# A change to a kernel

A Trainium2 kernel in Tile for eight cores. Each change is traced through the code before it is run; then its result is given, and at the end why.

## The inputs

From the reference program:

~~~python
D_MODEL = 2048
BATCH = 1
SEQ = 512
DEPTH = 1
GRID_W = 64
MIX_WIDTH = D_MODEL
MLA_HEADS = 8
MLA_NOPE = 128
MLA_ROPE = 64
MLA_V = 128
MLA_Q_RANK = 512
MLA_KV_RANK = 256
ROPE_THETA = 10000.0
NA_HEADS = 8
NA_HEAD_DIM = 128
NA_ROWS_MAX = 8
NA_COLS = 16
D_FF = 4 * D_MODEL
Q_BLOCK = 128
NORM_EPS = 1e-6
MLA_WIDTH = MLA_HEADS * MLA_V
NA_WIDTH = NA_HEADS * NA_HEAD_DIM
MLA_QK = MLA_NOPE + MLA_ROPE
IN_COLS = MLA_Q_RANK + MLA_KV_RANK + MLA_ROPE + 3 * NA_WIDTH
kernel_name = "hybrid_mla_natten_sqrelu_block"
_drawn_inputs = setup_float32
def setup_float32(seed: int = 0) -> dict:
    key = jax.random.key(0)
    ks = jax.random.split(key, 20)
    f32 = jnp.float32
    def nrm(k, shape, scale):
        return jax.random.normal(k, shape, f32) * scale
    def gain(k, n):
        return 1.0 + 0.02 * jax.random.normal(k, (DEPTH, n), f32)
    return {
        "x": jax.random.normal(ks[0], (BATCH, SEQ, D_MODEL), f32),
        "attn_norm_g": gain(ks[1], D_MODEL),
        "w_in": nrm(ks[2], (DEPTH, D_MODEL, IN_COLS), D_MODEL ** -0.5),
        "q_norm_g": gain(ks[3], MLA_Q_RANK),
        "w_uq": nrm(ks[4], (DEPTH, MLA_Q_RANK, MLA_HEADS * MLA_QK), MLA_Q_RANK ** -0.5),
        "kv_norm_g": gain(ks[5], MLA_KV_RANK),
        "w_ukv": nrm(ks[6], (DEPTH, MLA_KV_RANK, MLA_HEADS * (MLA_NOPE + MLA_V)), MLA_KV_RANK ** -0.5),
        "na_rpb": nrm(ks[7], (DEPTH, NA_HEADS, 2 * NA_ROWS_MAX - 1, 2 * NA_COLS - 1), 0.5),
        "mla_out_norm_g": gain(ks[8], MLA_WIDTH),
        "na_out_norm_g": gain(ks[9], NA_WIDTH),
        "w_out": nrm(ks[10], (DEPTH, MIX_WIDTH, D_MODEL), MIX_WIDTH ** -0.5),
        "mlp_norm_g": gain(ks[11], D_MODEL),
        "w_ff1": nrm(ks[12], (DEPTH, D_MODEL, D_FF), D_MODEL ** -0.5),
        "w_ff2": nrm(ks[13], (DEPTH, D_FF, D_MODEL), (1.5 * D_FF) ** -0.5),
        "final_norm_g": 1.0 + 0.02 * jax.random.normal(ks[14], (D_MODEL,), f32),
    }
def setup_float32(seed=0):
    import zlib
    import numpy as np
    out = dict(_drawn_inputs(seed))
    spreads = {}
    factors = {'q_norm_g': 5.861,
     'kv_norm_g': 3.314,
     'mla_out_norm_g': 5.713,
     'na_out_norm_g': 5.424,
     'mlp_norm_g': 4.31,
     'final_norm_g': 2.8}
    for name, (base, spread) in spreads.items():
        noise = np.random.default_rng([zlib.crc32(name.encode()), seed]).standard_normal(out[name].shape)
        drawn = base * np.exp(spread * noise) if base else spread * noise
        out[name] = __import__('jax').numpy.asarray(drawn.astype(out[name].dtype))
    for name, factor in factors.items():
        out[name] = (out[name] * factor).astype(out[name].dtype)
    return out
def setup_inputs():
    return {k: jnp.asarray(v).astype(jnp.bfloat16) for k, v in setup_float32(0).items()}
~~~

## The kernel

This version passes the check below. Parts that the changes do not touch are left out, as marked.

~~~python
import numpy as np
import ml_dtypes
import concourse.bass as bass
from concourse import mybir
BF = mybir.dt.bfloat16
F32 = mybir.dt.float32
ACT = mybir.ActivationFunctionType
ALU = mybir.AluOpType
AX = mybir.AxisListType
ALL = ("core_a", "core_b", "hbm")
EPS = 1e-6
NEG = -1e30
# ... lines 13 to 24 left out
def _constants():
    bf = ml_dtypes.bfloat16
    p = np.arange(128)
    ident = np.eye(128)
    flip = ((p[:, None] // 64 == p[None, :] // 64) & (p[:, None] % 64 + p[None, :] % 64 == 63)) * 1.0
    half = 32
    inv = 10000.0 ** (-np.arange(half, dtype=np.float64) / half)
    ang = inv[:, None] * np.arange(512)[None, :]
    cos64 = np.concatenate([np.cos(ang)] * 2, 0)
    sin64 = np.concatenate([np.sin(ang)] * 2, 0)
    cs = np.concatenate([cos64, sin64], 0)
    cos2 = np.concatenate([cos64, cos64], 0)
    sin2 = np.concatenate([sin64, sin64], 0)
    dup = np.zeros((128, 128))
    rot = np.zeros((128, 128))
    for m in range(128):
        k = m % 64
        dup[k, m] = 1.0
        if k < 32:
            rot[32 + k, m] = -1.0
        else:
            rot[k - 32, m] = 1.0
    u = p % 64
    c = 63 - u
    start = np.clip(c - 8, 0, 48)
    cp = np.arange(64)
    inw = (cp[None, :] >= start[:, None]) & (cp[None, :] < start[:, None] + 16)
    m01 = inw * 1.0
    mneg = np.where(inw, 0.0, NEG)
    sel = np.zeros((128, 64))
    for q in range(128):
# ... lines 56 to 70 stand in the diff
    out = outs[0]
    ident_np, pack_np = _constants()
# ... lines 73 to 81 stand in the diff
    from contextlib import ExitStack
    def after(dma, other):
        tc.add_manual_dep(
            dma.ins, other.ins.name, mybir.DependencyInfo(mybir.DependencyClass.Sync, mybir.DependencyReason.DATA), reason="turn"
        )
    with ExitStack() as es:
        per = es.enter_context(tc.sbuf_pool(name="per", bufs=1))
        work = es.enter_context(tc.sbuf_pool(name="work", bufs=2))
        psA = es.enter_context(tc.psum_pool(name="psA", bufs=1))
        psS = es.enter_context(tc.psum_pool(name="psS", bufs=3))
        psT = es.enter_context(tc.psum_pool(name="psT", bufs=1))
        es.enter_context(tc.manual_schedule())
        arena = es.enter_context(tc.sbuf_pool(name="arena", bufs=1))
        def at(kb, shape, dt, name):
            return arena.tile(shape, dt, name=name, tag=name, offset=kb * 1024)
# ... lines 97 to 101 left out
        def turn():
            turns[0] ^= 1
            return tpp[:, turns[0], :]
        ident = per.tile([128, 128], BF, name="ident")
        pack = per.tile([128, NPK], BF, name="pack")
        off = 0
        pk = {}
        for n, wd in PACK:
            pk[n] = pack[:, off : off + wd]
            off += wd
        warm = at(40, [128, 512], BF, "warm")
        nc.vector.memset(warm[:], 0.0)
        ones = per.tile([128, 128], BF, name="ones")
        nc.vector.memset(ones[:], 1.0)
        eps = per.tile([128, 1], F32, name="eps")
# ... lines 117 to 128 stand in the diff
        x2r = [per.tile([128, 8, 64], BF, name=f"x2r{h}") for h in range(2)]
        xss_all = per.tile([128, 8, 4], F32, name="xss_all")
# ... lines 131 to 137 stand in the diff
        T2 = per.tile([128, 14, 64], BF, name="T2")
        T2r = per.tile([128, 468], BF, name="T2r")
# ... lines 140 to 146 stand in the diff
            nc.scalar.activation(dst, src, ACT.Ln, bias=eps[:] if bias is None else bias, scale=1.0 / n)
# ... lines 148 to 164 stand in the diff
        nc.gpsimd.memset(rp[:], 0.0)
        nc.gpsimd.dma_start(out=rp[:, 48 : 48 + 465], in_=ins["na_rpb"][0, 0].rearrange("a b -> (a b)").rearrange("(o f) -> o f", o=1))
        nc.gpsimd.dma_start(out=rpb_d[:, :], in_=rp[:])
        def load_in(dst, col, lo, hi):
            return nc.sync.dma_start(
# ... lines 170 to 212 stand in the diff
                inc = cc.remote_dma_broadcast_einops(dst[:], src, remote_sem=sem, repeat=pat)
            else:
                inc = cc.remote_dma_broadcast_einops(dst[:], src, remote_sem=sem, rearrange=rearrange)
# ... lines 216 to 230 stand in the diff
            if gate is not None:
                after(d, gate)
            if len(seq) >= depth:
# ... lines 234 to 240 stand in the diff
        for r2_ in range(2):
            base = rpb_d[:, :]
            src = bass.AP(tensor=base.tensor, offset=(1 - r2_) * 31, ap=[[1, 64], [1, 468]])
# ... lines 244 to 257 stand in the diff
        qT = per.tile([128, 512], BF, name="qT")
        kT = per.tile([128, 512], BF, name="kT")
        nv = per.tile([128, 4, 128], BF, name="nv")
        qacc = psA.tile([128, 512], F32, name="qacc", tag="A1")
# ... lines 262 to 365 stand in the diff
            nc.vector.tensor_reduce(nm[:], sps[:], AX.X, ALU.max, negate=True)
            P = work.tile([128, 512], BF, name="P", bufs=3)
            sm = work.tile([128, 1], F32, name="sm", bufs=4)
            if scale is None:
                nc.scalar.activation(P[:], sps[:], ACT.Exp, bias=nm[:], accum_out=sm[:])
            else:
                nc.vector.tensor_tensor(nm[:], nm[:], scale, ALU.mult)
                nc.scalar.activation(P[:], sps[:], ACT.Exp, bias=nm[:], scale=scale, accum_out=sm[:])
            Pt[key] = (P, sm)
        def S_m(i):
            sps = psS.tile([128, 512], F32, name="sps", tag="S")
            nc.tensor.matmul(sps[:], qn[:, i * 128 : (i + 1) * 128], kn[:], start=True, stop=False)
            nc.tensor.matmul(sps[:], qr[:, i * 128 : (i + 1) * 128], krope[:], start=False, stop=True)
            softmax(sps, ("m", i), scale=rq[:, 0, i : i + 1])
        def S_n(i):
            sps = psS.tile([128, 512], F32, name="sps", tag="S")
            nc.tensor.matmul(sps[:], pk["flip"], T2[:, 6 - 2 * i : 14 - 2 * i, :].rearrange("p a b -> p (a b)"), start=True, stop=False)
            nc.tensor.matmul(sps[:], qT[:, i * 128 : (i + 1) * 128], kT[:], start=False, stop=True)
            softmax(sps, ("n", i))
        def B(kind, i):
            P, sm = Pt[kind, i]
            rs = work.tile([128, 1], F32, name="rs")
            nc.vector.reciprocal(rs[:], sm[:])
            nc.vector.tensor_scalar(P[:], P[:], rs[:], None, ALU.mult)
        def Tr(kind, i):
            P, sm = Pt.pop((kind, i))
            PT = PTm if kind == "m" else PTn
            tp = turn()
            for k in range(4):
                nc.tensor.transpose(tp[:, k * 128 : (k + 1) * 128], P[:, k * 128 : (k + 1) * 128], ident[:])
            nc.scalar.copy(PT[:, :, i * 128 : (i + 1) * 128], tp.rearrange("p (k q) -> p k q", k=4))
        sqs = {}
        def PV(kind, h, tag):
            v, PT, g, dst = (mv, PTm, gT[:, 24:25], a_all[h]) if kind == "m" else (nv, PTn, gT[:, 25:26], n_all[h])
            ops = psA.tile([128, 256], F32, name=f"{kind}ps", tag=tag)
            for k in range(4):
                nc.tensor.matmul(ops[:], v[:, k, :], PT[:, k, h * 256 : h * 256 + 256], start=k == 0, stop=k == 3)
            oT = per.tile([128, 256], BF, name=f"{kind}T{h}")
            nc.vector.tensor_scalar(oT[:], ops[:], g, None, ALU.mult)
            sq = per.tile([128, 256], BF, name=f"{kind}sq{h}")
            nc.scalar.activation(sq[:], ops[:], ACT.Square)
            sqs[kind, h] = sq
            return bcast(dst, oT[:])
        def Row(kind, h):
            dst = (ass_all if kind == "m" else nss_all)[h]
            sps = psS.tile([128, 256], F32, name="sps", tag="S")
            nc.tensor.matmul(sps[0:1, :], ones[:, 0:1], sqs[kind, h][:], start=True, stop=True)
            row = per.tile([1, 256], BF, name=f"{kind}row{h}")
            nc.vector.tensor_copy(row[:], sps[0:1, :])
            bcast(dst, row[:], "R p f -> S (R p) f")
        def vproj(lo, hi):
            for k in range(lo, hi):
                for t in range(4):
                    nc.tensor.matmul(vacc[:, t * 128 : (t + 1) * 128], xT[:, k, t * 128 : (t + 1) * 128], wqkv[2][:, k, :], start=(k == 0 and t == 0), stop=(k == 15 and t == 3), skip_group_check=True)
        def row_rms(rows, name):
            bps = psS.tile([128, 256], F32, name="sps", tag="S")
            nc.tensor.matmul(bps[:], ones[0:8, :], rows[:], start=True, stop=True)
            r = per.tile([128, 256], F32, name=name)
            inv_rms(r[:], bps[:], 1024)
            return r
        def wide(r):
            return r[:].unsqueeze(1).broadcast_to([128, 2, 256])
        def out_a(h, tag):
            psa = psA.tile([128, 2, 256], F32, name="psa", tag=tag)
            for m in range(2):
                for k in range(8):
                    nc.tensor.matmul(psa[:, m, :], wo[:, k, m * 128 : (m + 1) * 128], a_all[h][:, k, :], start=k == 0, stop=k == 7)
            return psa
        def base_x(h, psa, rab):
            t1 = work.tile([128, 2, 256], F32, name="t1")
            nc.vector.tensor_tensor(t1[:], psa[:], wide(rab), ALU.mult)
            b_ = at(40 + 2 * h, [128, 2, 256], F32, f"bx{h}")
            nc.vector.tensor_tensor(b_[:], t1[:], xTo[:, :, h * 256 : (h + 1) * 256], ALU.add)
            g_ = at(44 + 2 * h, [128, 2, 256], F32, f"gx{h}")
            for m in range(2):
                nc.scalar.activation(g_[:, m, :], b_[:, m, :], ACT.Copy, scale=gT[:, 26 + m : 27 + m])
            return b_, g_
        def norm_n(h):
            rnb = row_rms(nss_all[h], f"rnb{h}")
            rng = at(36 + 2 * h, [128, 2, 256], F32, f"rng{h}")
            for m in range(2):
                nc.vector.tensor_scalar(rng[:, m, :], rnb[:], gT[:, 26 + m : 27 + m], None, ALU.mult)
            return rnb, rng
        def out_n(h, tags, rng):
# ... lines 450 to 452 left out
            for m in range(2):
                ps = psA.tile([128, 256], F32, name="psn", tag=tags[m])
                for k in range(8):
                    nc.tensor.matmul(ps[:], wo[:, 8 + k, m * 128 : (m + 1) * 128], n_all[h][:, k, :], start=k == 0, stop=k == 7)
                t2 = work.tile([128, 256], F32, name="t2")
                nc.vector.tensor_tensor(t2[:], ps[:], rng[:, m, :], ALU.mult)
                nc.vector.tensor_tensor(x2g[:, m, :], t2[:], gx[h][:, m, :], ALU.add)
                sent.append(bcast(x2T[h][m], x2g[:, m, :]))
                psn.append(ps)
            return psn, sent[1]
        x2qs = []
        x2bs = []
        def own_x2(h, psn, rnb):
            t1 = work.tile([128, 2, 256], F32, name="t1")
            for m in range(2):
                nc.vector.tensor_tensor(t1[:, m, :], psn[m][:], rnb[:], ALU.mult)
            x2b = per.tile([128, 8, 2, 2, 16], BF, name=f"x2b{h}")
            x2q = per.tile([128, 2, 256], BF, name=f"x2q{h}")
            r4 = lambda ap: ap.rearrange("p (t s j) -> p t s j", t=2, s=8)
            for m in range(2):
                ov = x2b[:, :, m, :, :].rearrange("p s t j -> p t s j")
                nc.vector.tensor_tensor(ov, r4(t1[:, m, :]), r4(bx[h][:, m, :]), ALU.add)
                nc.scalar.activation(r4(x2q[:, m, :]), ov, ACT.Square)
# ... lines 476 to 511 stand in the diff
        Tr("n", 0)
        vproj(11, 13)
        B("n", 1)
        S_n(3)
# ... lines 516 to 523 stand in the diff
        PV("n", 0, "A0")
        Tr("n", 3)
        psa0 = out_a(0, "A1")
        Row("n", 0)
        PV("n", 1, "A3")
        rab1 = row_rms(ass_all[1], "rab1")
        psa1 = out_a(1, "A2")
        load_w1(1)
        bx[0], gx[0] = base_x(0, psa0, rab0)
        Row("n", 1)
        rnb0, rng0 = norm_n(0)
        psn0, x2_sent0 = out_n(0, ("A0", "A3"), rng0)
        bx[1], gx[1] = base_x(1, psa1, rab1)
        rnb1, rng1 = norm_n(1)
        psn1, x2_sent1 = out_n(1, ("A1", "A2"), rng1)
# ... lines 539 to 542 left out
        for h in range(2):
            bcast(x2r[h], x2bs[h][:].rearrange("p s m t j -> p s (m t j)"), rearrange="R p S f -> S p R f")
        w2 = at(0, [128, 8, 2048], BF, "w2")
        w23 = ins["w_ff2"][0].rearrange("(k p) e -> p k e", p=128)
# ... lines 547 to 549 left out
        hT = at(32, [128, 8, 512], BF, "hT")
        recv = [at(48 + 4 * t, [128, 2048], BF, f"recv{t}") for t in range(4)]
        fin = [at(64 + 4 * t, [128, 8, 256], BF, f"fin{t}") for t in range(4)]
        ff = 2
        def bank(shape):
            nonlocal ff
            ff += 1
            return psA.tile(shape, F32, name="ffp", tag=f"A{ff % 4}")
        for h in range(2):
            for g in range(2):
                if g == 0 and h == 0:
                    pss = [psS.tile([128, 256], F32, name="ffs", tag="S") for _ in range(3)]
                    pss += [psA.tile([128, 256], F32, name="ffp", tag="A0")]
                else:
                    pss = [bank([128, 256]) for _ in range(4)]
                order = [(q, m) for m in range(2) for q in range(4)] if h == 0 and g == 0 else [(q, m) for q in range(4) for m in range(2)]
                for q, m in order:
# ... lines 567 to 573 stand in the diff
                        nc.vector.tensor_tensor(hT[:, mt, h * 256 : (h + 1) * 256], rl[:], rl[:], ALU.mult)
                if h == 0 and g == 0:
                    xsp = psS.tile([128, 4], F32, name="xsp", tag="S")
                    for t in range(4):
                        for m in range(2):
                            nc.tensor.matmul(xsp[:, t : t + 1], x2qs[t // 2][:, m, (t % 2) * 128 : (t % 2) * 128 + 128], ones[:, 0:1], start=m == 0, stop=m == 1)
                    xss = per.tile([128, 4], F32, name="xss")
                    nc.vector.tensor_copy(xss[:], xsp[:])
                    bcast(xss_all, xss[:])
                    c1.__exit__(None, None, None)
        r2 = per.tile([128, 4], F32, name="r2")
        nc.vector.tensor_reduce(r2[:], xss_all[:].rearrange("p r t -> p t r"), AX.X, ALU.add)
        nc.vector.tensor_scalar(r2[:], r2[:], 1.0 / 2048, EPS, ALU.mult, ALU.add)
        nc.vector.reciprocal(r2[:], r2[:])
        x2o = []
        for h in range(2):
            o_ = per.tile([128, 8, 4, 32], BF, name=f"x2o{h}")
            nc.gpsimd.memset(o_[:], 0.0)
            for par in range(2):
                nc.gpsimd.tensor_copy(
                    o_[:, par::2, :, par * 16 : par * 16 + 16],
                    x2r[h][:, par::2, :].rearrange("p r (q j) -> p r q j", j=16),
                )
            x2o.append(o_)
        c2 = tc.collective(replica_groups=G, shared_outs=[r[:] for r in recv] + [f[:] for f in fin], sems=13)
        cc = c2.__enter__()
        s2 = cc.sems
        zt_ = {}
        def residual(t):
            z = psS.tile([128, 256], F32, name="z", tag="S")
            for c in range(4):
                for kk in range(4):
                    nc.tensor.matmul(
                        z[32 * c : 32 * c + 32, (kk % 2) * 128 : (kk % 2) * 128 + 128],
                        x2o[t // 2][:, 2 * c + kk // 2, 2 * (kk % 2) + t % 2, :], ident[:], start=kk == 0, stop=False, skip_group_check=True,
                    )
            zt_[t] = z
        def arrive(t, lo, hi):
            z = zt_[t]
            for half in range(2):
                for c in range(lo, hi):
                    nc.tensor.matmul(
                        z[32 * c : 32 * c + 32, :], pk["sel"][:, 32 * half : 32 * half + 32],
                        recv[t][:, c * 512 + half * 256 : c * 512 + half * 256 + 256], start=False, stop=half == 1, skip_group_check=True,
                    )
        grpf = per.tile([128, 128], F32, name="grpf")
        nc.gpsimd.tensor_copy(grpf[:], pk["grp"])
        def squares(t):
            junk = work.tile([128, 256], BF, name="zjunk")
            zs = work.tile([128, 1], F32, name="zs")
            nc.scalar.activation(junk[:], zt_[t][:], ACT.Square, accum_out=zs[:])
            return zs
        def finish(t, zs):
            zt = psS.tile([128, 1], F32, name="zt", tag="S")
            nc.tensor.matmul(zt[:, 0:1], grpf[:], zs[:], start=True, stop=True)
            rf = work.tile([128, 1], F32, name="rf")
            inv_rms(rf[:], zt[:, 0:1], 2048)
            o = work.tile([128, 256], BF, name="o")
            nc.vector.scalar_tensor_tensor(o[:], zt_[t][:], rf[:], g_fin[:], ALU.mult, ALU.mult)
            return o
        def gather(t, o):
            parts = 1 if t < 3 else 2
            n = 128 // parts
            for i in range(parts):
                dst = fin[t][:, 8 // parts * i : 8 // parts * (i + 1), :]
                sem = s2[8 + t + i]
                inc = cc.remote_dma_broadcast_einops(dst, o[n * i : n * i + n, :], remote_sem=sem, repeat="R (c p) f -> S (R p) c f", sizes={"c": 8 // parts})
                cc.wait_inc(sem, inc, acquire=[dst])
                w = 2048 // parts
                eng = nc.scalar if i else nc.sync
                eng.dma_start(out=out[0, t * 128 : t * 128 + 128, i * w : i * w + w], in_=dst.rearrange("p c f -> p (c f)"))
        for t in range(4):
            y = work.tile([128, 2048], BF, name="y")
            pieces = (2, 4) if t < 3 else (3, 4)
            lo = 0
            for c in range(4):
                if t == 3 and c == 3:
                    for half in range(2):
                        lo_, hi_ = c * 512 + half * 256, c * 512 + half * 256 + 256
                        ps = bank([128, 256])
                        for k in range(8):
                            nc.tensor.matmul(ps[:], hT[:, k, t * 128 : (t + 1) * 128], w2[:, k, lo_:hi_], start=k == 0, stop=k == 7)
                        nc.vector.tensor_scalar(y[:, lo_:hi_], ps[:], r2[:, t : t + 1], None, ALU.mult)
                    sl = slice(c * 512, (c + 1) * 512)
                    sem = s2[2 * t + 1]
                    inc = cc.remote_dma_broadcast_einops(recv[t][:, sl], y[:, sl], remote_sem=sem, rearrange="R (S p) f -> S (R p) f")
                    cc.wait_inc(sem, inc, acquire=[recv[t][:, sl]])
                    continue
                ps = bank([128, 512])
                for k in range(8):
                    nc.tensor.matmul(ps[:], hT[:, k, t * 128 : (t + 1) * 128], w2[:, k, c * 512 : (c + 1) * 512], start=k == 0, stop=k == 7)
                sl = slice(c * 512, (c + 1) * 512)
                if c % 2 == 0:
                    nc.scalar.activation(y[:, sl], ps[:], ACT.Copy, scale=r2[:, t : t + 1])
                else:
                    nc.vector.tensor_scalar(y[:, sl], ps[:], r2[:, t : t + 1], None, ALU.mult)
                if c + 1 in pieces:
                    sl = slice(lo * 512, (c + 1) * 512)
                    sem = s2[2 * t + pieces.index(c + 1)]
                    inc = cc.remote_dma_broadcast_einops(recv[t][:, sl], y[:, sl], remote_sem=sem, rearrange="R (S p) f -> S (R p) f")
                    cc.wait_inc(sem, inc, acquire=[recv[t][:, sl]])
                    lo = c + 1
# ... lines 676 to 685 left out
~~~

## The check

Each version is built for the chip and then run in the instruction-level simulator with its race detector on. The run must end, and the outputs must be finite and agree with the reference within bounds. A version can fail by a data race, a semaphore race, a deadlock, NaN or inf, wrong values, a read of memory that it has not written, or a refusal by the build. The simulator fills memory that was never written with NaN and refuses most reads of bytes that still belong to an earlier tile. Tile gives a tile its slot at its first write; tiles of one tag take their slots in the order in which the code first writes them, while other ready work may be reordered; a deadlock over slots is found when the kernel is built. The race detector takes semaphore waits and drains, with what follows from them, as order. Queue order serves between TensorE's matmuls and transposes, except in the row-tile case below; on another engine it does not order a compute instruction's write after an earlier compute instruction's read, whatever the distance. It also counts as data races, when nothing orders them, two engines on one PSUM bank and 32-partition quadrant, reads included; two matmuls from different row tiles of one tiling mode into one bank and quadrant; and two Pool instructions in which different Q7 cores both read or both write the same 16 partitions, the cores being counted from each operand's start partition. A wait on an engine's compute instruction covers its earlier compute instructions. Most reads of SBUF or PSUM bytes last written under another tensor's name are refused, padding included.

## Change 1, to the kernel above

~~~diff
--- before.py
+++ after.py
@@ -56,15 +56,16 @@
         sel[q, q % 16] = 1.0
         sel[q, 48 + q % 16] = 1.0
     grp = (p[:, None] % 16 == p[None, :] % 16) * 1.0
-    s2 = np.stack([p < 4, (p >= 4) & (p < 6)], 1) * 1.0
-    skv = np.repeat(s2[:, 1:2], 128, 1)
+    h2, g4 = p // 4, p % 4
+    s2 = np.stack([(h2 == hh) & sel_ for hh in range(2) for sel_ in (g4 < 2, g4 == 2)], 1) * 1.0
+    skv = np.concatenate([np.repeat(s2[:, 1:2], 128, 1), np.repeat(s2[:, 3:4], 128, 1)], 1)
     bfpack = np.concatenate([dup, rot, s2, skv, cos2, sin2, cs, flip, m01, mneg, sel, grp], 1).astype(bf)
     return ident.astype(bf), bfpack
-PACK = (("dup", 128), ("rot", 128), ("s2", 2), ("skv", 128), ("cos2", 512), ("sin2", 512), ("cs", 512),
+PACK = (("dup", 128), ("rot", 128), ("s2", 4), ("skv", 256), ("cos2", 512), ("sin2", 512), ("cs", 512),
         ("flip", 128), ("m01", 64), ("mneg", 64), ("sel", 64), ("grp", 128))
-PACK0 = 386
-PACKC = 1410
-PACK1 = 1922
+PACK0 = 516
+PACKC = 1540
+PACK1 = 2052
 def kernel(tc, ins, outs):
     nc = tc.nc
     G = [list(range(8))]
@@ -73,9 +74,9 @@
     ident_d = nc.inline_tensor(ident_np, name="ident_c")
     pack_d = nc.inline_tensor(pack_np, name="pack_c")
     NPK = pack_np.shape[1]
-    pid = nc.sync.partition_id()
+    pid = nc.sync.snap(nc.sync.partition_id())
     pid_v = nc.vector.partition_id()
-    pid_g = nc.gpsimd.partition_id()
+    pid_a = nc.scalar.partition_id()
     rpb_d = nc.dram_tensor("rpb_pad", [1, 576], BF)
     x3 = ins["x"][0].rearrange("(t p) d -> p t d", p=128)
     w_in = ins["w_in"][0]
@@ -117,12 +118,13 @@
         nc.vector.memset(eps[:], EPS)
         zero = per.tile([128, 1], F32, name="zero")
         nc.vector.memset(zero[:], 0.0)
-        w1 = per.tile([128, 16, 1024], BF, name="w1")
+        w1 = []
         wo = at(72, [128, 16, 256], BF, "wo")
         lat_all = at(48, [128, 8, 512], BF, "lat_all")
         n_all = [at(56 + 4 * h, [128, 8, 256], BF, f"n_all{h}") for h in range(2)]
         a_all = [at(64 + 4 * h, [128, 8, 256], BF, f"a_all{h}") for h in range(2)]
-        lss_all = per.tile([8, 512], BF, name="lss_all")
+        lss_all = per.tile([8, 256], BF, name="lss_all")
+        ms_all = per.tile([128, 8, 2], F32, name="ms_all")
         nss_all = [per.tile([8, 256], BF, name=f"nss_all{h}") for h in range(2)]
         ass_all = [per.tile([8, 256], BF, name=f"ass_all{h}") for h in range(2)]
         x2T = [[per.tile([128, 8, 256], BF, name=f"x2T{h}{m}") for m in range(2)] for h in range(2)]
@@ -131,7 +133,7 @@
         graw = per.tile([16, 128], BF, name="graw")
         graw2 = per.tile([32, 128], BF, name="graw2")
         gT = per.tile([128, 32], F32, name="gT")
-        gcol = per.tile([128, 1], F32, name="gcol")
+        gcol = per.tile([128, 2], F32, name="gcol")
         g_fin = per.tile([128, 256], BF, name="g_fin")
         wuq = per.tile([128, 4, 256], BF, name="wuq")
         wukv = per.tile([128, 2, 256], BF, name="wukv")
@@ -140,7 +142,7 @@
         rp = per.tile([1, 576], BF, name="rp")
         xTo = per.tile([128, 2, 512], F32, name="xTo")
         xown = per.tile([128, 4, 256], BF, name="xown")
-        ss = per.tile([128, 4, 4], F32, name="ss")
+        ss = per.tile([128, 2, 5], F32, name="ss")
         rx = per.tile([128, 4], F32, name="rx")
         rb = per.tile([128, 512], F32, name="rb")
         def inv_rms(dst, src, n, bias=None):
@@ -148,17 +150,24 @@
             nc.scalar.activation(dst, dst, ACT.Exp, scale=-0.5)
         xn = at(0, [128, 4, 2048], BF, "xn")
         xT = at(16, [128, 16, 512], BF, "xT")
-        wl = at(32, [128, 16, 128], BF, "wl")
+        wl = at(72, [128, 16, 256], BF, "wl")
         wqkv = [at(36 + 4 * j, [128, 16, 128], BF, f"wn{j}") for j in range(3)]
         nc.gpsimd.memset(graw2[:], 1.0)
-        nc.sync.dma_start(out=ident[:], in_=ident_d[:, :])
+        chunks = ((0, 2), (2, 6), (6, 10), (10, 14), (14, 16))
+        x_in = ins["x"][0]
+        nc.scalar.dma_start(out=ident[:], in_=ident_d[:, :])
         nc.scalar.dma_start(out=graw[:], in_=ins["attn_norm_g"][0].rearrange("(k p) -> k p", p=128))
+        for lo, hi in chunks:
+            nc.scalar.dma_start(
+                out=wl[:, lo:hi, :],
+                in_=w_in[lo * 128 : hi * 128, bass.ds(pid_a % 4 * 256, 256)].rearrange("(k p) e -> p k e", p=128),
+            )
         for name, lo, hi in (("q_norm_g", 16, 20), ("kv_norm_g", 20, 22), ("mla_out_norm_g", 24, 25), ("na_out_norm_g", 25, 26), ("mlp_norm_g", 26, 28)):
             nc.gpsimd.dma_start(out=graw2[lo:hi, :], in_=ins[name][0].rearrange("(k p) -> k p", p=128))
         c1 = tc.collective(
             replica_groups=G,
-            shared_outs=[t[:] for t in (lat_all, lss_all, *n_all, *a_all, *nss_all, *ass_all, *x2T[0], *x2T[1], *x2r, xss_all)],
-            sems=17,
+            shared_outs=[t[:] for t in (lat_all, lss_all, ms_all, *n_all, *a_all, *nss_all, *ass_all, *x2T[0], *x2T[1], *x2r, xss_all)],
+            sems=18,
         )
         cc = c1.__enter__()
         slots = iter(cc.sems)
@@ -170,43 +179,58 @@
                 out=dst[:, lo:hi, :],
                 in_=w_in[lo * 128 : hi * 128, bass.ds(pid * 128 + col, 128)].rearrange("(k p) e -> p k e", p=128),
             )
-        for lo, hi in ((0, 4), (4, 8), (8, 12), (12, 16)):
-            nc.sync.dma_start(out=xn[:, :, lo * 128 : hi * 128], in_=x3[:, :, lo * 128 : hi * 128])
-            if hi % 4 == 0:
-                load_in(wl, 0, hi - 4, hi)
+        def load_x(other, lo, hi):
+            row = pid // 4 * 256
+            if other:
+                row = 256 - row
+            return nc.sync.dma_start(
+                out=xn[:, 2 * other : 2 * other + 2, lo * 128 : hi * 128],
+                in_=x_in[bass.ds(row, 256), lo * 128 : hi * 128].rearrange("(t p) d -> p t d", p=128),
+            )
+        for lo, hi in chunks:
+            load_x(0, lo, hi)
         uq3 = ins["w_uq"][0].rearrange("(k p) e -> p k e", p=128)
         nc.sync.dma_start(out=wuq[:, :, 0:192], in_=uq3)
         nc.sync.dma_start(out=wukv[:], in_=ins["w_ukv"][0].rearrange("(k p) e -> p k e", p=128))
         nc.sync.dma_start(out=pack[:, 0:PACK0], in_=pack_d[:, 0:PACK0])
-        load_in(wqkv[0], 832, 0, 8)
-        nc.sync.dma_start(out=pack[:, PACK0:PACKC], in_=pack_d[:, PACK0:PACKC])
-        load_in(wqkv[0], 832, 8, 16)
         wps = psS.tile([128, 512], F32, name="wps", tag="S")
         for i in range(9):
             nc.tensor.matmul(wps[:], warm[:, 0:128], warm[:], start=True, stop=True)
         gps = turn()[:, 0:16]
         nc.tensor.transpose(gps, graw[:], ident[0:16, 0:16])
         nc.vector.tensor_copy(gT[:, 0:16], gps)
-        zacc = psA.tile([128, 512], F32, name="zacc", tag="A0")
+        zacc = [psA.tile([128, 256], F32, name=f"zacc{m}", tag=f"A{3 * m}") for m in range(2)]
         def latent(k):
-            nc.tensor.matmul(zacc[:], wl[:, k, :], xT[:, k, :], start=k == 0, stop=k == 15)
-        def square_x(c, t):
-            junk = work.tile([128, 512], BF, name="junk")
-            nc.scalar.activation(junk[:], xn[:, t, c * 512 : (c + 1) * 512], ACT.Square, accum_out=ss[:, t, c : c + 1])
+            for m in range(2):
+                nc.tensor.matmul(zacc[m][:], wl[:, k, m * 128 : (m + 1) * 128], xT[:, k, 0:256], start=k == 0, stop=k == 15)
+        def square_x(c):
+            lo, hi = chunks[c]
+            for t in range(2):
+                junk = work.tile([128, 512], BF, name="junk")
+                nc.scalar.activation(junk[:, 0 : (hi - lo) * 128], xn[:, t, lo * 128 : hi * 128], ACT.Square, accum_out=ss[:, t, c : c + 1])
+        def flip_x(k, other, on_act=False):
+            tp = psS.tile([128, 256], BF, name="xtp", tag="S")
+            for t in range(2):
+                nc.tensor.transpose(tp[:, t * 128 : (t + 1) * 128], xn[:, 2 * other + t, k * 128 : (k + 1) * 128], ident[:])
+            dst = xT[:, k, 256 * other : 256 * other + 256]
+            if on_act:
+                nc.scalar.activation(dst, tp[:], ACT.Copy, scale=gT[:, k : k + 1])
+            else:
+                nc.vector.tensor_scalar(dst, tp[:], gT[:, k : k + 1], None, ALU.mult)
         for k in range(16):
-            square_x(k // 4, k % 4)
-            tp = psS.tile([128, 512], BF, name="xtp", tag="S")
-            for t in range(4):
-                nc.tensor.transpose(tp[:, t * 128 : (t + 1) * 128], xn[:, t, k * 128 : (k + 1) * 128], ident[:])
-            nc.vector.tensor_scalar(xT[:, k, :], tp[:], gT[:, k : k + 1], None, ALU.mult)
+            for c, (lo, hi) in enumerate(chunks):
+                if lo == k:
+                    square_x(c)
+            flip_x(k, 0)
             if k >= 2:
                 latent(k - 2)
+            if k == 9:
+                gps2 = turn()[:, 0:32]
+                nc.tensor.transpose(gps2, graw2[:], ident[0:32, 0:32])
+                nc.vector.tensor_copy(gT[:, 16:32], gps2[:, 16:32])
+                nc.vector.tensor_copy(gcol[:], gT[:, bass.ds(pid_v % 4 * 2 + 16, 2)])
         latent(14)
-        gps2 = turn()[:, 0:32]
-        nc.tensor.transpose(gps2, graw2[:], ident[0:32, 0:32])
         latent(15)
-        nc.vector.tensor_copy(gT[:, 16:32], gps2[:, 16:32])
-        nc.vector.tensor_copy(gcol[:], gT[:, bass.ds(pid_v + 16, 1)])
         def bcast(dst, src, pat="R p f -> S p R f", rearrange=None):
             sem = next(slots)
             if rearrange is None:
@@ -216,15 +240,16 @@
             trig = cc.last_trigger
             cc.wait_inc(sem, inc, acquire=[dst[:]])
             return trig
-        zl = per.tile([128, 512], BF, name="zl")
-        ms = per.tile([128, 4], F32, name="ms")
-        nc.vector.tensor_reduce(ms[:], ss[:], AX.X, ALU.add)
-        zl_done = nc.vector.tensor_scalar(zl[:], zacc[:], gcol[:], None, ALU.mult)
-        lat_sent = bcast(lat_all, zl[:])
-        nc.gpsimd.tensor_copy(xown[:], xn[:, :, bass.ds(pid_g * 256, 256)])
-        inv_rms(rx[:], ms[:], 2048)
-        zsq = per.tile([128, 512], BF, name="zsq")
-        nc.scalar.activation(zsq[:], zacc[:], ACT.Square)
+        zl = per.tile([128, 2, 256], BF, name="zl")
+        mso = per.tile([128, 2], F32, name="mso")
+        nc.vector.tensor_reduce(mso[:], ss[:], AX.X, ALU.add)
+        bcast(ms_all, mso[:])
+        nc.scalar.activation(zl[:, 1, :], zacc[1][:], ACT.Copy, scale=gcol[:, 1:2])
+        zl_done = nc.vector.tensor_scalar(zl[:, 0, :], zacc[0][:], gcol[:, 0:1], None, ALU.mult)
+        lat_sent = bcast(lat_all, zl[:].rearrange("p m f -> p (m f)"))
+        zsq = per.tile([128, 2, 256], BF, name="zsq")
+        for m in range(2):
+            nc.scalar.activation(zsq[:, m, :], zacc[m][:], ACT.Square)
         seq = []
         def load(out_, in_, gate=None, depth=2):
             d = nc.sync.dma_start(out=out_, in_=in_)
@@ -234,7 +259,13 @@
                 after(d, seq[-depth])
             seq.append(d)
             return d
-        after(nc.sync.dma_start(out=pack[:, PACKC:PACK1], in_=pack_d[:, PACKC:PACK1]), zl_done)
+        for i in range(2):
+            d = load_x(1, 8 * i, 8 * i + 8)
+            if i == 0:
+                after(d, zl_done)
+        nc.sync.dma_start(out=pack[:, PACK0:PACK1], in_=pack_d[:, PACK0:PACK1])
+        for i in range(2):
+            load_in(wqkv[0], 832, 8 * i, 8 * i + 8)
         for i in range(2):
             load_in(wqkv[1], 832 + 1024, 8 * i, 8 * i + 8)
         nc.sync.dma_start(out=pack[:, PACK1:NPK], in_=pack_d[:, PACK1:NPK])
@@ -244,14 +275,16 @@
             nc.sync.dma_start(out=T2r[r2_ * 64 : (r2_ + 1) * 64], in_=src)
         for i in range(2):
             load_in(wqkv[2], 832 + 2048, 8 * i, 8 * i + 8)
+        nc.sync.dma_start(out=xown[:], in_=x3[:, :, bass.ds(pid * 256, 256)])
         wo3 = ins["w_out"][0].rearrange("(k p) e -> p k e", p=128)
         for i in range(2):
             load(wo[:, 8 * i : 8 * i + 8, :], wo3[:, 8 * i : 8 * i + 8, :])
         load(g_fin[:], bass.AP(tensor=ins["final_norm_g"], offset=0, ap=[[256, 8], [0, 16], [1, 256]]))
         def load_w1(b, gate=None):
+            w1.append(at(80 + 8 * b, [128, 16, 256], BF, f"w1_{b}"))
             for i in range(2):
                 load(
-                    w1[:, 8 * i : 8 * i + 8, b * 256 : (b + 1) * 256],
+                    w1[b][:, 8 * i : 8 * i + 8, :],
                     ins["w_ff1"][0, i * 1024 : (i + 1) * 1024, b * 256 : (b + 1) * 256].rearrange("(k p) e -> p k e", p=128),
                     gate,
                 )
@@ -262,104 +295,109 @@
         def proj(acc, j, lo, hi):
             for k in range(lo, hi):
                 nc.tensor.matmul(acc[:], wqkv[j][:, k, :], xT[:, k, :], start=k == 0, stop=k == 15)
+        zrp = psS.tile([128, 256], F32, name="zrp", tag="S")
+        for m in range(2):
+            nc.tensor.matmul(zrp[0:1, :], ones[:, 0:1], zsq[:, m, :], start=m == 0, stop=m == 1)
+        zrow = per.tile([1, 256], BF, name="zrow")
+        nc.vector.tensor_copy(zrow[:], zrp[0:1, :])
+        bcast(lss_all, zrow[:], "R p f -> S (R p) f")
+        wps2 = psS.tile([128, 512], F32, name="wps", tag="S")
+        for i in range(6):
+            nc.tensor.matmul(wps2[:], warm[:, 0:128], warm[:], start=True, stop=True)
+        nc.vector.tensor_scalar(wuq[:, :, 192:224], wuq[:, :, 160:192], -1.0, None, ALU.mult)
+        nc.vector.tensor_copy(wuq[:, :, 224:256], wuq[:, :, 128:160])
+        ms = per.tile([128, 4], F32, name="ms")
+        nc.vector.tensor_copy(ms[:].rearrange("p (h t) -> p h t", h=2), ms_all[:, 0::4, :])
+        inv_rms(rx[:], ms[:], 2048)
         exq = per.tile([128, 4], F32, name="exq")
         nc.vector.tensor_scalar(exq[:], ms[:], EPS / 2048, EPS * EPS, ALU.mult, ALU.add)
+        des = []
+        for t in range(4):
+            de = work.tile([128, 128], BF, name="de", bufs=4)
+            nc.vector.tensor_scalar(de[:], ident[:], exq[:, t : t + 1], 256.0, ALU.mult, ALU.mult)
+            des.append(de)
         his = []
-        for t in range(2):
+        for t in range(4):
             hi = work.tile([128, 128], BF, name="dhi", bufs=4)
             lo = work.tile([128, 128], BF, name="dlo", bufs=4)
             nc.vector.tensor_scalar(hi[:], ident[:], rx[:, t : t + 1], None, ALU.mult)
             nc.vector.scalar_tensor_tensor(lo[:], ident[:], rx[:, t : t + 1], hi[:], ALU.mult, ALU.subtract)
             his.append((hi, lo))
-        proj(qacc, 0, 0, 5)
-        zrp = psS.tile([128, 512], F32, name="zrp", tag="S")
-        nc.tensor.matmul(zrp[0:1, :], ones[:, 0:1], zsq[:], start=True, stop=True)
-        zrow = per.tile([1, 512], BF, name="zrow")
-        nc.vector.tensor_copy(zrow[:], zrp[0:1, :])
-        bcast(lss_all, zrow[:], "R p f -> S (R p) f")
-        for t in range(2, 4):
-            hi = work.tile([128, 128], BF, name="dhi", bufs=4)
-            lo = work.tile([128, 128], BF, name="dlo", bufs=4)
-            nc.vector.tensor_scalar(hi[:], ident[:], rx[:, t : t + 1], None, ALU.mult)
-            nc.vector.scalar_tensor_tensor(lo[:], ident[:], rx[:, t : t + 1], hi[:], ALU.mult, ALU.subtract)
-            his.append((hi, lo))
-        proj(qacc, 0, 5, 8)
-        rps = psS.tile([128, 512], F32, name="rps", tag="S")
-        for t, (hi, lo) in enumerate(his):
-            sl = rps[:, t * 128 : (t + 1) * 128]
-            nc.tensor.matmul(sl, ones[:], hi[:], start=t == 0, stop=False, skip_group_check=True)
-            nc.tensor.matmul(sl, ones[:], lo[:], start=False, stop=t == 3, skip_group_check=True)
-        nc.scalar.copy(rb[:], rps[:])
-        des = []
-        for t in range(4):
-            de = work.tile([128, 128], BF, name="de", bufs=4)
-            nc.vector.tensor_scalar(de[:], ident[:], exq[:, t : t + 1], 256.0, ALU.mult, ALU.mult)
-            des.append(de)
-        proj(qacc, 0, 8, 10)
-        for m in range(2):
-            tp = turn()
-            for t in range(4):
-                nc.tensor.transpose(tp[:, t * 128 : (t + 1) * 128], xown[:, t, m * 128 : (m + 1) * 128], ident[:])
-            nc.scalar.copy(xTo[:, m, :], tp)
         kvb = psA.tile([128, 512], F32, name="kvb", tag="A0")
         for t in range(4):
             nc.tensor.matmul(kvb[:, t * 128 : (t + 1) * 128], ones[:], des[t][:], start=t == 0, stop=False, skip_group_check=True)
-        proj(qacc, 0, 10, 12)
-        nc.vector.tensor_scalar(wuq[:, :, 192:224], wuq[:, :, 160:192], -1.0, None, ALU.mult)
-        nc.vector.tensor_copy(wuq[:, :, 224:256], wuq[:, :, 128:160])
-        cosr = at(13, [128, 512], BF, "cosr")
-        sinr = at(14, [128, 512], BF, "sinr")
-        nc.gpsimd.tensor_tensor(cosr[:], pk["cos2"], rb[:], ALU.mult)
-        nc.gpsimd.tensor_tensor(sinr[:], pk["sin2"], rb[:], ALU.mult)
+        def lat(j):
+            return lat_all[:, j // 2 :: 4, (j % 2) * 256 : (j % 2) * 256 + 256]
+        def row_rx():
+            rps = psS.tile([128, 512], F32, name="rps", tag="S")
+            for t, (hi, lo) in enumerate(his):
+                sl = rps[:, t * 128 : (t + 1) * 128]
+                nc.tensor.matmul(sl, ones[:], hi[:], start=t == 0, stop=False, skip_group_check=True)
+                nc.tensor.matmul(sl, ones[:], lo[:], start=False, stop=t == 3, skip_group_check=True)
+            nc.scalar.copy(rb[:], rps[:])
+        def own_x():
+            for m in range(2):
+                tp = turn()
+                for t in range(4):
+                    nc.tensor.transpose(tp[:, t * 128 : (t + 1) * 128], xown[:, t, m * 128 : (m + 1) * 128], ident[:])
+                nc.scalar.copy(xTo[:, m, :], tp)
         win = T2r[:]
         win = bass.AP(tensor=win.tensor, offset=win.offset, ap=[win.ap[0], [31, 14], [1, 64]])
         nc.gpsimd.tensor_tensor(T2[:], win, pk["mneg"].unsqueeze(1).broadcast_to([128, 14, 64]), ALU.add)
-        qn = at(8, [128, 512], BF, "qn")
-        qr = at(9, [128, 512], BF, "qr")
-        kn = at(10, [128, 512], BF, "kn")
-        mv = at(11, [128, 4, 128], BF, "mv")
-        krope = at(12, [128, 512], BF, "krope")
-        k1 = at(32, [128, 512], F32, "k1")
-        k2 = at(34, [128, 512], F32, "k2")
+        qn = at(104, [128, 512], BF, "qn")
+        qr = at(105, [128, 512], BF, "qr")
+        kn = at(106, [128, 512], BF, "kn")
+        mv = at(107, [128, 4, 128], BF, "mv")
+        krope = at(108, [128, 512], BF, "krope")
+        k1 = at(88, [128, 512], F32, "k1")
+        k2 = at(90, [128, 512], F32, "k2")
         kx = psS.tile([128, 512], F32, name="kx", tag="S")
-        nc.tensor.matmul(kx[:], pk["dup"][0:64, :], lat_all[0:64, 6, :], start=True, stop=True)
+        nc.tensor.matmul(kx[:], pk["dup"][0:64, :], lat(6)[0:64], start=True, stop=True)
         kr = psS.tile([128, 512], F32, name="kr", tag="S")
-        nc.tensor.matmul(kr[:], pk["rot"][0:64, :], lat_all[0:64, 6, :], start=True, stop=True)
-        nc.vector.tensor_tensor(k1[:], kx[:], cosr[:], ALU.mult)
-        nc.vector.tensor_tensor(k2[:], kr[:], sinr[:], ALU.mult)
-        nc.vector.tensor_tensor(krope[:], k1[:], k2[:], ALU.add)
-        nc.tensor.matmul(kvb[:], pk["skv"][0:8, :], lss_all[:], start=False, stop=True, skip_group_check=True)
-        rkvb = at(0, [128, 512], F32, "rkvb")
-        inv_rms(rkvb[:], kvb[:], 256, bias=zero[:])
+        nc.tensor.matmul(kr[:], pk["rot"][0:64, :], lat(6)[0:64], start=True, stop=True)
         qps = psA.tile([128, 512], F32, name="qps", tag="A2")
         for k in range(4):
-            nc.tensor.matmul(qps[:], wuq[:, k, 0:128], lat_all[:, k, :], start=k == 0, stop=k == 3)
+            nc.tensor.matmul(qps[:], wuq[:, k, 0:128], lat(k), start=k == 0, stop=k == 3)
         nc.scalar.copy(qn[:], qps[:])
+        row_rx()
+        for hh in range(2):
+            nc.tensor.matmul(kvb[:, hh * 256 : hh * 256 + 256], pk["skv"][0:8, hh * 128 : hh * 128 + 128], lss_all[:], start=False, stop=hh == 1, skip_group_check=True)
+        rkvb = at(110, [128, 512], F32, "rkvb")
+        inv_rms(rkvb[:], kvb[:], 256, bias=zero[:])
         kps = psA.tile([128, 512], F32, name="kps", tag="A3")
         for k in range(2):
-            nc.tensor.matmul(kps[:], wukv[:, k, 0:128], lat_all[:, 4 + k, :], start=k == 0, stop=k == 1)
+            nc.tensor.matmul(kps[:], wukv[:, k, 0:128], lat(4 + k), start=k == 0, stop=k == 1)
+        q2ps = psS.tile([128, 512], F32, name="q2ps", tag="S")
+        for k in range(4):
+            nc.tensor.matmul(q2ps[:], wuq[:, k, 128:256], lat(k), start=k == 0, stop=k == 3)
+        nc.vector.tensor_tensor(k1[:], kx[:], pk["cos2"], ALU.mult)
+        nc.vector.tensor_tensor(k2[:], kr[:], pk["sin2"], ALU.mult)
+        nc.vector.tensor_tensor(k1[:], k1[:], k2[:], ALU.add)
+        nc.vector.tensor_tensor(qr[:], q2ps[:], pk["cs"], ALU.mult)
         nc.vector.tensor_tensor(kn[:], kps[:], rkvb[:], ALU.mult)
+        nc.vector.tensor_tensor(krope[:], k1[:], rb[:], ALU.mult)
         stp = psS.tile([128, 8], F32, name="stp", tag="S")
         for t in range(4):
-            nc.tensor.matmul(stp[:, 2 * t : 2 * t + 2], lss_all[:, t * 128 : (t + 1) * 128], pk["s2"][0:8, :], start=True, stop=True)
+            nc.tensor.matmul(stp[:, 2 * t : 2 * t + 2], lss_all[:, (t % 2) * 128 : (t % 2) * 128 + 128], pk["s2"][0:8, (t // 2) * 2 : (t // 2) * 2 + 2], start=True, stop=True)
         rq = per.tile([128, 2, 4], F32, name="rq")
         st3 = stp[:].rearrange("p (t j) -> p j t", j=2)
         nc.vector.scalar_tensor_tensor(rq[:, 0, :], st3[:, 0, :], 1.0 / 512, exq[:], ALU.mult, ALU.add)
         nc.vector.scalar_tensor_tensor(rq[:, 1, :], st3[:, 1, :], 1.0 / 256, exq[:], ALU.mult, ALU.add)
         inv_rms(rq[:], rq[:], 1, bias=zero[:])
-        q2ps = psS.tile([128, 512], F32, name="q2ps", tag="S")
-        for k in range(4):
-            nc.tensor.matmul(q2ps[:], wuq[:, k, 128:256], lat_all[:, k, :], start=k == 0, stop=k == 3)
-        nc.vector.tensor_tensor(qr[:], q2ps[:], pk["cs"], ALU.mult)
         nc.vector.tensor_scalar(rq[:, 0, :], rq[:, 0, :], 192 ** -0.5, None, ALU.mult)
         vps = psA.tile([128, 512], F32, name="vps", tag="A2")
         for t in range(4):
             for k in range(2):
-                nc.tensor.matmul(vps[:, t * 128 : (t + 1) * 128], lat_all[:, 4 + k, t * 128 : (t + 1) * 128], wukv[:, k, 128:256], start=k == 0, stop=k == 1)
+                nc.tensor.matmul(
+                    vps[:, t * 128 : (t + 1) * 128], lat_all[:, (t // 2) * 4 + 2, k * 256 + (t % 2) * 128 : k * 256 + (t % 2) * 128 + 128],
+                    wukv[:, k, 128:256], start=k == 0, stop=k == 1,
+                )
         for t in range(4):
             nc.scalar.activation(mv[:, t, :], vps[:, t * 128 : (t + 1) * 128], ACT.Copy, scale=rq[:, 1, t : t + 1])
-        PTm = at(0, [128, 4, 512], BF, "PTm")
-        PTn = at(4, [128, 4, 512], BF, "PTn")
+        for k in range(8):
+            flip_x(k, 1, k % 2 == 0)
+        PTm = at(96, [128, 4, 512], BF, "PTm")
+        PTn = at(100, [128, 4, 512], BF, "PTn")
         Pt = {}
         def softmax(sps, key, scale=None):
             nm = work.tile([128, 1], F32, name="nm", bufs=4)
@@ -476,36 +514,44 @@
             x2qs.append(x2q)
             x2bs.append(x2b)
         bx, gx = [None] * 2, [None] * 2
-        proj(qacc, 0, 12, 16)
+        hv = pid_v // 4 * 256
+        def unrotate(dst, acc, scale):
+            for o, pos in ((0, hv), (1, 256 - hv)):
+                sl = bass.ds(pos, 256)
+                nc.vector.scalar_tensor_tensor(dst[:, sl], acc[:, 256 * o : 256 * o + 256], scale, rb[:, sl], ALU.mult, ALU.mult)
         S_m(0)
         S_m(1)
         S_m(2)
-        kacc = psA.tile([128, 512], F32, name="kacc", tag="A0")
-        proj(kacc, 1, 0, 7)
+        for k in range(8, 16):
+            flip_x(k, 1, k % 2 == 0)
+        proj(qacc, 0, 0, 6)
         B("m", 0)
         Tr("m", 0)
-        nc.vector.scalar_tensor_tensor(qT[:], qacc[:], 128 ** -0.5, rb[:], ALU.mult, ALU.mult)
-        proj(kacc, 1, 7, 10)
+        proj(qacc, 0, 6, 10)
         B("m", 1)
         Tr("m", 1)
         B("m", 2)
         S_m(3)
-        proj(kacc, 1, 10, 12)
+        proj(qacc, 0, 10, 13)
         Tr("m", 2)
-        PV("m", 0, "A1")
-        proj(kacc, 1, 12, 16)
+        PV("m", 0, "A3")
+        kacc = psA.tile([128, 512], F32, name="kacc", tag="A0")
+        proj(qacc, 0, 13, 16)
         B("m", 3)
-        nc.vector.tensor_tensor(kT[:], kacc[:], rb[:], ALU.mult)
+        unrotate(qT, qacc, 128 ** -0.5)
         Tr("m", 3)
+        proj(kacc, 1, 0, 8)
+        PV("m", 1, "A1")
+        Row("m", 0)
+        proj(kacc, 1, 8, 16)
+        unrotate(kT, kacc, 1.0)
+        Row("m", 1)
         vacc = psA.tile([128, 512], F32, name="vacc", tag="A2")
         vproj(0, 5)
         S_n(0)
-        PV("m", 1, "A3")
         S_n(1)
-        Row("m", 0)
         vproj(5, 8)
         S_n(2)
-        Row("m", 1)
         load_w1(0)
         vproj(8, 11)
         B("n", 0)
@@ -516,8 +562,14 @@
         Tr("n", 1)
         vproj(13, 16)
         B("n", 2)
-        for t in range(4):
-            nc.scalar.activation(nv[:, t, :], vacc[:, t * 128 : (t + 1) * 128], ACT.Copy, scale=rx[:, t : t + 1])
+        tv = pid_v // 4 * 2
+        for o, pos in ((0, tv), (1, 2 - tv)):
+            sl = bass.ds(pos, 2)
+            nc.vector.tensor_tensor(
+                nv[:, sl, :], vacc[:, 256 * o : 256 * o + 256].rearrange("p (t e) -> p t e", t=2),
+                rx[:, sl].unsqueeze(2).broadcast_to([128, 2, 128]), ALU.mult,
+            )
+        own_x()
         Tr("n", 2)
         rab0 = row_rms(ass_all[0], "rab0")
         B("n", 3)
@@ -567,7 +619,7 @@
                     mt = 4 * g + q
                     ps = pss[q]
                     for k in range(8):
-                        nc.tensor.matmul(ps[:], w1[:, 2 * k + m, mt * 128 : (mt + 1) * 128], x2T[h][m][:, k, :], start=m == 0 and k == 0, stop=m == 1 and k == 7)
+                        nc.tensor.matmul(ps[:], w1[mt // 2][:, 2 * k + m, (mt % 2) * 128 : (mt % 2) * 128 + 128], x2T[h][m][:, k, :], start=m == 0 and k == 0, stop=m == 1 and k == 7)
                     if m == 1:
                         rl = work.tile([128, 256], F32, name="rl")
                         nc.scalar.activation(rl[:], ps[:], ACT.Relu)
~~~

### Trace

1. Hunks in order.
- Constants: `s2` becomes 4 columns, `skv` 256; PACK0/PACKC/PACK1 become 516/1540/2052.
- Ids: `pid` is snapped, `pid_a` added, `pid_g` gone.
- Tiles: `w1` becomes a list of arena tiles at 80+8b KiB; `lss_all` [8,256], `ms_all` new, `gcol` two columns, `ss` [128,2,5].
- Loads: `wl` moves to 72 KiB with 256 columns, on ACT; c1 takes 18 semaphores; x is loaded by token halves.
- Latent: `zacc` is two tiles on A0 and A3; `flip_x` and `square_x` work on half the tokens.
- Broadcasts: `ms_all` first, then `lat_all`, later `lss_all`.
- Middle: `wps2` reads `warm`; `lat(j)` replaces `lat_all[:, j, :]`; qn, kn, PTm, k1, rkvb move to 88–112 KiB.
- Attention: `unrotate`, a split `nv` write, `own_x` later, PV tags changed; the first MLP layer indexes `w1[mt // 2]`.

2. Pack widths. 128+128+4+256 = 516; +1024 = 1540; +512 = 2052. The load `pack[:, PACK0:PACK1]` covers cos2, sin2, cs and the next starts at PACK1, so every column is written. `s2` rows: p=0,1 give column 0, p=2 column 1, p=4,5 column 2, p=6 column 3. `skv` repeats columns 1 and 3.

3. Columns per core. Core g of four reads `pid_a % 4 * 256`: g=0,1 the 512 q columns, g=2 the 256 kv columns, g=3 rope 768:832 plus 192 NA columns, below 3904. `gcol` takes gT columns 16..23 in pairs. Columns 22 and 23 come from rows of `graw2` that only `nc.gpsimd.memset(graw2[:], 1.0)` writes, so rope gets gain 1. The copy into gcol stands at k==9, before both zl writes.

4. Token halves. Core 5 has `row = 256`, so xn[:, 0:2] holds tokens 256..511 and the other load uses 0. `latent` reads xT[:, k, 0:256], written by `flip_x(k, 0)` two trips earlier; trips 14 and 15 follow the loop. `square_x` fires at k = 0, 2, 6, 10, 14, so all five ss columns are written before the reduce. Widths 256 and 512 fit junk.

5. Ranks. `lat(6)` picks ranks 3 and 7, m=0: the rope columns of both halves in natural token order. `lat(4)` and `lat(5)` pick ranks 2 and 6; `lat(0..3)` ranks 0,4 then 1,5. For mv, t=3 reads rank 6 at k*256+128. `ms_all[:, 0::4, :]` takes ranks 0 and 4. stp for t=3 reads lss columns 128:256 with s2 columns 2:4. All agree.

6. Operand shape of `lat(k)`: [128, 2, 256] against a flat [128, 512] output. Both stream 512 elements, partition step one row, one bank out. Legal for the engine; the builder's own shape test is not visible, so a small risk of refusal stays.

7. Semaphores. c1 broadcasts: ms, lat, lss, four PV, four Row, four x2T, two x2r, one xss = 18. `sems=18` matches, each used once.

8. Arena overlap. wl and wo both sit at 72–80. wl's last read is `latent(15)`, wo's first write is the later `load(wo...)`. k1 and k2 (88–92) and then w1_1: `load_w1(1)` comes after krope. PTm, PTn, qn, rkvb lie under w1_2 and w1_3, whose loads are in left-out lines; the printed lines do not show where.

9. Does `warm` survive until `wps2`? warm is at 40–41 KiB, and wqkv[1] is `at(36 + 4 * j)` = 40–44. The load `load_in(wqkv[1], ...)` is written before the six `wps2` matmuls. wqkv[1] gets its slot at its first write, which must wait for warm's release, and that depends on every accessor, wps2 included. So the question is a cycle: does wps2 need anything behind that DMA on SP? wps2 needs an S slot (released by xtp readers) and TensorE order behind zrp, which needs zsq from ACT and `ones`. ACT and DVE work before that needs ss, zacc and gcol, none of it loaded behind wqkv[1]. SP stalls, TensorE runs wps2, warm is released, SP goes on. wps2 is in PSUM and wqkv[1] in SBUF, so code order of first writes binds nothing between these two, and wps2 is ready work. No cycle shows; only a scheduler that allocated in strict global code order would stop here, and `tc.manual_schedule()` is not explained by the printed lines.

10. S slots, three of them. kx and kr are held while rps takes the third; `nc.scalar.copy(rb[:], rps[:])` frees it for q2ps, before k1 reads kx. stp follows the k1 and k2 products. Eight flip_x tiles and then S_m(0..2) rotate with readers on ACT or DVE. The second run of flip_x waits for the softmax reads of S_m, which depend on rq and nm only. No cycle.

11. PSUM tags. A0: zacc[0], kvb, kacc, PV n0. A1: qacc, then PV m1, written after `unrotate(qT, ...)`. A2: qps, vps, vacc, psa1. A3: zacc[1], kps, PV m0, PV n1. Each successor follows its predecessor's last reader in code. P has three buffers: S_m(3) follows Tr m0, and S_n(0..2) follow Tr m3. hi, lo and de have four each, four made.

12. Rotation undone. For core 5, hv=256: qacc columns 0:256 go to qT 256:512 and columns 256:512 to 0:256, with rb at the same positions. kT likewise. nv: tv=2, vacc columns 0:256 are tiles 2,3. rb and rx are in natural order. The DVE reads one PSUM and one SBUF tensor, which the Trainium skill's PSUM page allows (at most one tensor input from PSUM).

13. Algebra of the key. krope = (kx·cos2 + kr·sin2)·rb equals the former product with rb folded into cos and sin; k1 is float32. kvb holds 256·exq on the diagonal of each token plus the kv squares, as before.

14. PSUM groups.

15. xown and space. xown is loaded with natural tokens from x3 on SP before wo; `own_x` reads it before base_x reads xTo. The 32 KiB of w1 leave the per pool and the arena grows from 80 to 112, so the total hardly moves.

16. Weighing. No fault is certain. The riskiest access is the late read of `warm` under wqkv[1]; it closes because the wps2 matmuls depend on nothing behind `load_in(wqkv[1], ...)`. The second risk is the three-dimensional moving operand. The forecast is a pass; a build-time deadlock over warm's slot is the likeliest alternative.

Verdict before the run: it passes the check (chance of passing: 66 in 100).

### Result

The version passed the check.

## Why change 1 passed

A near version deadlocked:

~~~text
concourse.bass_interp.DeadlockException: Deadlock detected!
Tile k1_421 (needed by I-456, InstTensorTensor from kernel.py::373) is waiting for a slot of tag 'k1' (without tag= or offset=, a tile's tag is its name) of pool 'arena' (bufs=1); live tiles on the bytes of that tag's free slots: wo_132.
Tile stp_462 (needed by I-463, InstMatmult from kernel.py::381) is waiting for a slot of tag 'S' of pool 'psS' (bufs=3); all of that tag's slots are held by kr_425, kx_423, q2ps_451.
If the tiles on a line above must be live at the same time, raise bufs= for their tag or give some of them another tag.
[cut]
~~~

From that version to this one:

~~~diff
--- before.py
+++ after.py
@@ -350,6 +350,6 @@
         mv = at(107, [128, 4, 128], BF, "mv")
         krope = at(108, [128, 512], BF, "krope")
-        k1 = at(72, [128, 512], F32, "k1")
-        k2 = at(74, [128, 512], F32, "k2")
+        k1 = at(88, [128, 512], F32, "k1")
+        k2 = at(90, [128, 512], F32, "k2")
         kx = psS.tile([128, 512], F32, name="kx", tag="S")
         nc.tensor.matmul(kx[:], pk["dup"][0:64, :], lat(6)[0:64], start=True, stop=True)
~~~

The near version broke at the bytes given to `k1` and `k2`. Each takes 2 KiB: `k1 = at(88, ...)`, `k2 = at(90, ...)`. `wo = at(72, [128, 16, 256], BF, "wo")` takes 72–80 KiB, and its load is written before the rope products. It is freed only after the output projections `out_a` and `out_n`.

The near version had `k1` at 72 and `k2` at 74, inside `wo`. Its message says so: `k1_421`, needed by I-456, waits while `wo_132` is live on those bytes. By the code, `wo` waits for the projections, these for attention, attention for `krope`, and `krope` for `k1`: a cycle. `stp_462` is the follow-on: `kx_423` and `kr_425` await the two products and `q2ps_451` the `qr` product behind them on the vector queue.

At 88–92 the later tenant is `w1_1`, 88–96, first written by `load_w1(1)`, after `psa1 = out_a(1, "A2")` and so after `krope` in code. The rule, from the message: a tile gets its slot only when no live tile holds those bytes. The pass shows the builder found an order; Tile keeps the first writes of overlapping tiles placed by offset in program order, so the `w1_1` load waits for the last use of `k1` and `k2`.

On a chip. No chip run of this version is shown, and a pass in the simulator leaves that open.

The trace in hindsight. The forecast was right. Step 8 decided it: it put `wo` at 72–80, `k1` and `k2` at 88–92, and `load_w1(1)` after `krope`.

Step 10 is false: softmax reads "which depend on rq and nm only". They read `sps`, made from `qn`, `kn`, `qr` and `krope`, and the Exp writes a `P` slot. Through `krope` they depend on `k1`, the tile the near version could not place. Step 13 is wrong on one detail: only `des` is diagonal, and the `ones` matmul spreads 256·exq of each token over every partition of `kvb`.

Step 16 ranked `warm` as riskiest; the near run broke at `k1`. The pass settles, for the build and simulator, `warm` under `wqkv[1]`, the three-dimensional operand of step 6, and the `w1_2` and `w1_3` loads of step 8, which rested on left-out lines. Step 9 guessed at the scheduler.

To carry over. When scratch tiles move to fixed offsets, list which tile is live on those bytes at their first write, and check that its last reader does not depend on the scratch.
